# A change to a kernel

A Trainium2 kernel in raw Bass. Each change is traced through the code before it is run; then its result is given, and at the end why.

## The inputs

From the reference program:

~~~python
D_MODEL = 1024
BATCH = 1
SEQ = 512
DEPTH = 2
MIX_WIDTH = D_MODEL
CONV_A_WIDTH = MIX_WIDTH // 4
DIFF_WIDTH = MIX_WIDTH // 2
CONF_WIDTH = MIX_WIDTH - CONV_A_WIDTH - DIFF_WIDTH
N_DIFF_HEADS = 4
DIFF_HEAD_DIM = DIFF_WIDTH // (2 * N_DIFF_HEADS)
DIFF_V_DIM = 2 * DIFF_HEAD_DIM
SHORT_CONV_K = 3
CONF_CONV_K = 31
ROPE_THETA = 10000.0
Q_BLOCK = 128
FFN_HIDDEN = -(-8 * D_MODEL // (3 * 256)) * 256
RMS_EPS = 1e-6
LN_EPS = 1e-5
IN_SPLITS = [CONV_A_WIDTH, CONV_A_WIDTH, CONV_A_WIDTH,
             DIFF_WIDTH, DIFF_WIDTH, DIFF_WIDTH,
             2 * CONF_WIDTH]
IN_WIDTH = sum(IN_SPLITS)
DEPTH_2 = 1
CHUNK = 64
EPS = 1e-6
A_HEADS = 8
A_DK = 128
A_DV = 128
A_QK = A_HEADS * A_DK
A_VW = A_HEADS * A_DV
CONV_K = 4
A_CONV_CH = 2 * A_QK + A_VW
B_HEADS = 16
B_DH = 64
B_W = B_HEADS * B_DH
BAND_CHUNKS = 8
BAND_LEN = (BAND_CHUNKS + 1) * CHUNK
MAX_REL = 256
N_REL = (CHUNK - 1) + MAX_REL + 1
MEM_LEN = 256
M_HEADS = 4
M_DH = D_MODEL // M_HEADS
def setup_inputs(seed=0):
    out = dict(first_inputs(seed))
    for name, value in second_inputs(seed + 1).items():
        if name != "x":
            out[name + "_2"] = value
    return out
def setup_inputs(seed=0):
    import zlib
    import numpy as np
    out = dict(_drawn_inputs(seed))
    spreads = {}
    factors = {'glu_b': 4.56,
     'conf_ln_g': 4.948,
     'conf_ln_b': 4.841,
     'diff_subln_g': 3.403,
     'ffn_norm_g': 2.713,
     'norm_mix_2': 4.711,
     'head_norm_2': 8.0,
     'norm_xattn_2': 8.0,
     'norm_mem_2': 8.0,
     'norm_ffn_2': 15.004,
     'norm_final_2': 7.963}
    for name, (base, spread) in spreads.items():
        noise = np.random.default_rng([zlib.crc32(name.encode()), seed]).standard_normal(out[name].shape)
        drawn = base * np.exp(spread * noise) if base else spread * noise
        out[name] = __import__('jax').numpy.asarray(drawn.astype(out[name].dtype))
    for name, factor in factors.items():
        out[name] = (out[name] * factor).astype(out[name].dtype)
    return out
~~~

## The kernel

This version passes the check below. Parts that the changes do not touch are left out, as marked.

~~~python
import math
from contextlib import ExitStack
import numpy as np
import concourse.bass as bass
from concourse import mybir
F32 = mybir.dt.float32
F32R = mybir.dt.float32r
I32 = mybir.dt.int32
ALU = mybir.AluOpType
ACT = mybir.ActivationFunctionType
AX = mybir.AxisListType.X
P = 128
S = 512
# ... lines 14 to 17 left out
HALF = FC // 2
# ... lines 19 to 74 left out
def memory(nc, ctx):
# ... lines 76 to 86 left out
    def run(off, limit, *named):
        out = []
        for name, shape in named:
            t, off = at(name, shape, off, F32, limit)
            out.append(t)
        return out
    m.X = sb("X", [P, DC, S])
    m.HH = sb("HH", [P, DC, S], F32R)
    m.HL = sb("HL", [P, DC, S], F32R)
    m.WR = [sb(f"WR{i}", [P, 2048]) for i in range(2)]
    m.WH = [sb(f"WH{i}", [P, 2048], F32R) for i in range(2)]
    m.WL = [sb(f"WL{i}", [P, 2048], F32R) for i in range(2)]
    con_off = cur[0]
    m.CON = sb("CON", [P, NCON])
    lam_off = (cur[0] + VEC["lam0"] * 4 + 31) // 32 * 32
    m.VECS = sb("VECS", [P, NVEC + 8])
    m.RSTD = sb("RSTD", [P, S])
    m.RCOL = sb("RCOL", [P, 4])
    m.STAT = [sb(f"STAT{i}", [P, S]) for i in range(2)]
    m.SQ = [sb(f"SQ{i}", [P, S]) for i in range(2)]
    m.SMALL = sb("SMALL", [P, 256])
    m.NEWT = sb("NEWT", [P, 4])
    g0 = cur[0]
    b0 = end // 64 * 64 - 2 * HALF * S * 4
    m.BH, b1 = at("BH", [P, HALF, S], b0, F32R)
    m.BL, _ = at("BL", [P, HALF, S], b1, F32R)
    m.PB = [ctx.enter_context(nc.psum_tensor(f"PB{i}", [P, S], F32)) for i in range(8)]
    tail0, tail1 = b0 + 8 * S * 4, b1 + 8 * S * 4
    m.POSI, _ = at("POSI", [P, S], b0 + 10 * S * 4, I32)
    m.POSF, m.ANG, m.KF = run(tail1, end, ("POSF", [P, S]), ("ANG", [P, S]), ("KF", [P, S]))
    qr2, qr3 = at("qr2", [P, S], b0 + 10 * S * 4)[0], at("qr3", [P, S], b1 + 10 * S * 4)[0]
    m.COS, m.SIN = run(g0, b0, ("COS", [P, S]), ("SIN", [P, S]))
    g1 = g0 + 4096
    names = [("qr0", [P, S]), ("qr1", [P, S]), ("Q", [P, 4, S]), ("K", [P, 4, S]), ("VT", [P, 4, S]), ("cx", [P, 2 + S]),
             ("cp0", [P, 30 + S]), ("cp1", [P, 30 + S]), ("cc0", [P, S]), ("cc1", [P, S]), ("ct", [P, S]), ("sm", [P, 96]), ("rcos", [P, S])]
    names += [(f"pa{i}{n}", [P, S]) for i in range(3) for n in range(2)]
    m.qr0, m.qr1, m.Q, m.K, m.VT, m.cx, cp0, cp1, cc0, cc1, m.ct, m.sm, rcos, *pa = run(g1, b0, *names)
    pa += run(tail1, end, ("pa30", [P, S]), ("pa31", [P, S]))
    m.RCOS, m.RSIN, m.R2 = rcos, m.ct, rcos
    m.qr, m.cp, m.cc, m.cacc = (m.qr0, m.qr1, qr2, qr3), (cp0, cp1), (cc0, cc1), m.qr0
    m.pa = [pa[2 * i:2 * i + 2] for i in range(4)]
    m.ao = run(tail0, b1, ("ao0", [P, S]), ("ao1", [P, S]))
    m.ff1 = run(g1, b0, ("ff1a", [P, S]), ("ff1b", [P, S]), ("ff1c", [P, S]))
    m.ff2 = run(g0, b0, ("ff2a", [P, S]), ("ff2b", [P, S]), ("ff2c", [P, S]))
    m.S2, = run(g0 + 3 * 4096, b0, ("S2", [P, S]))
    d0 = g0 + 16512
    dn = [("O", [P, 8, S]), ("Rplace", [P, S]), ("idplace", [P, P]), ("UU", [P, 2, P]), ("SS", [P, 2, P]),
          ("RC", [P, 4, 4, 8]), ("l2c", [P, 8]), ("zc", [P, 8])]
    for g in range(2):
        dn += [(f"UT{g}", [P, 2, S]), (f"WT{g}", [P, 2, S]), (f"PT{g}", [P, 2, S]), (f"QD{g}", [P, 2, S]),
               (f"KD{g}", [P, 2, S]), (f"EL{g}", [P, 2, 8])]
    dn += [("ZZ1", [P, S]), ("ZZ", [P, S]), ("TT", [P, S]), ("YY", [P, S])]
    for i in range(2):
        dn += [(f"UM{i}", [P, S]), (f"bk{i}", [P, S]), (f"bv{i}", [P, S])]
    dn += [("z0", [P, S]), ("z1", [P, S]), ("DT", [P, S])]
    off, spot = d0, {}
    for name, shape in dn:
        spot[name] = off
        off += (int(np.prod(shape[1:])) * 4 + 31) // 32 * 32
    assert off <= end, off - end
    t = {name: at(name, shape, spot[name])[0] for name, shape in dn if not name.endswith("place")}
    m.O, m.RC, m.l2c, m.zc = (t[n] for n in ("O", "RC", "l2c", "zc"))
    causal = con_off + 4 * C_CAUS
    m.UU, m.SS = ([t[n], at(n + "1", [P, 2, P], causal + 1024 * i, F32, con_off + 4 * C_INCL)[0]] for i, n in enumerate(("UU", "SS")))
    m.UT, m.WT, m.PT, m.QD, m.KD, m.EL = ([t[f"{n}{g}"] for g in range(2)] for n in ("UT", "WT", "PT", "QD", "KD", "EL"))
    m.DT = t["DT"]
    m.ZZ = [t["ZZ"], t["ZZ1"]]
    m.TT = [t["TT"], at("TT1", [P, S], spot["Rplace"])[0]]
    m.YY = [t["YY"], at("YY1", [P, S], con_off + 4 * C_RST)[0]]
    m.UM, m.bk, m.bv, m.zs = ([t[f"{n}{i}"] for i in range(2)] for n in ("UM", "bk", "bv", "z"))
# ... lines 157 to 165 stand in the diff
    m.OH, _ = at("OH", [P, DC, S], spot["UT0"], F32R, spot["KD0"])
    mem_off = b0 - 8 * 256 * 4 - 1056
    m.MT, m.mr, m.mc = run(mem_off, b0, ("MT", [P, 8, 256]), ("mr", [P, 256]), ("mc", [P, 4]))
    m.ML, _ = at("ML", [P, 8, 256], mem_off, F32R)
    s0 = g0 + 16384
    names = []
    for i in range(2):
        names += [(f"QB{i}", [P, S]), (f"KB{i}", [P, S]), (f"VB{i}", [P, 4, 256])]
    names += [(f"b{n}{i}{j}", [P, S]) for i in range(2) for j in range(2) for n in "tp"]
    names += [("bsm", [P, 32])]
    t = dict(zip([n for n, _ in names], run(s0, mem_off, *names)))
    m.QB, m.KB, m.VB = ([t[f"{n}B{i}"] for i in range(2)] for n in "QKV")
    m.bt, m.bp = ([[t[f"b{n}{i}{j}"] for j in range(2)] for i in range(2)] for n in "tp")
    m.bsm = t["bsm"]
    bo0, = run(tail0, b1, ("bo0", [P, S]))
    bo1, = run(tail1, end, ("bo1", [P, S]))
    m.bo = (bo0, bo1)
    m.R1, = run(s0, mem_off, ("R1", [P, S]))
    m.SGB = m.X
    m.MH, kk0 = at("MH", [P, 8, 256], g0 + 8192, F32R)
    m.QX, = run(g0, g0 + 8192, ("QX", [P, 4, S]))
    names = [("KK", [P, 8, 256]), ("VV", [P, 2, D]), ("xsm", [P, 64])]
    for i in range(2):
        names += [(f"xp{i}", [P, 2, 256]), (f"xpt{i}", [P, 2, S])]
    t = dict(zip([n for n, _ in names], run(kk0, mem_off, *names)))
    m.KK, m.VV, m.xsm = t["KK"], t["VV"], t["xsm"]
    m.xp, m.xpt = ([t[f"{n}{i}"] for i in range(2)] for n in ("xp", "xpt"))
    xo0, = run(tail0, b1, ("xo0", [P, 2, S]))
    xo1, = run(tail1, end, ("xo1", [P, 2, S]))
    m.xo = (xo0, xo1)
    return m
KINDS = {
    "wload": (), "consts": (), "split": ("A:whi", "G:wlo"), "splitd": ("A:whi", "A:wneg"), "mm": (), "memload": (), "bias": ("G:bias",),
    "gain": ("A:hh", "V:hl"), "sq0": ("A:sq0",), "sq": ("A:sq", "V:acc"), "res": ("V:res",),
# ... lines 200 to 207 left out
    "score": (), "smax": ("V:smax0", "V:smax1"), "sexp": ("A:sexp",), "snorm": ("V:snorm",),
    "strans": ("A:strans",), "spv": ("A:spv",), "hnorm": ("V:hnorm",),
    "ffn": ("V:ff1", "A:ff2", "V:ff3", "V:ff"),
    "gg": ("V:gg",),
    "padz": ("V:padz",), "rs2": ("V:rcol", "V:c1"),
    "gates1": ("V:ab", "A:beta"), "soft1": ("V:dtb", "A:edt", "A:alog"), "soft2": ("V:udt", "A:ldt"), "soft3": (),
    "gates3": ("V:dcum", "V:rg", "V:rlast", "A:reg", "A:rdec"),
    "gates4": ("A:rct",), "gates5": ("A:rhi", "V:rlo"),
    "nt": ("V:nt",), "dq1": ("V:dq1",), "dq2": ("V:dq2",), "dq3": ("A:dq3",),
    "p1": ("A:p1q",), "p2": ("A:pks",), "peq": ("V:peq",), "prow": (), "p4": ("V:p4a", "V:p4", "A:pdec"), "p4n": ("V:pkn",), "p4d": ("V:pdn",),
    "p5": (), "p6": ("V:psq",), "p6v": ("A:pbv",),
    "p8": (), "p9": ("V:pbk", "A:pkd"), "p11": (), "p12": ("V:pum",), "p13": (),
    "p14": ("V:ppt",), "p15": ("V:pqd", "V:pel"),
    "i1": ("V:iz0", "V:iz"), "i2": ("A:it",), "i3": ("V:iy",), "i4": (),
    "i6z": ("V:izn",), "i7u": (), "i7w": (), "i8u": ("A:iut",), "i8w": ("A:iwt",),
    "c1": ("V:c1u",), "c2": (), "c3a": (), "c3": ("A:c3",), "c4": ("V:c4",),
    "za": ("V:za1",), "zact": ("A:za",), "zg": ("V:zg1", "V:zg"), "ga": ("V:ga1",), "gact": ("A:ga",), "ya": ("V:ya",),
    "bqin": ("V:bq",), "bkin": ("V:bkk",), "bvin": ("A:bv",), "bsc": ("V:bmax",), "bscore": (), "bexp": ("A:bexp",),
    "bnorm": ("V:bnorm",), "btrans": ("A:btrans",), "bpv": ("A:bpv",),
    "gb": ("V:gb1",), "gbact": ("A:gb",), "ysum": ("V:ys1", "V:ysum"), "yop": ("A:hh", "V:hl"),
    "mssq0": ("A:mssq0",), "mssq": ("A:mssq", "V:macc"), "mop": ("A:bh", "V:blv"),
    "mkin": ("V:mk",), "mvin": ("A:mv",), "mqin": ("V:mq",), "xscore": (), "xmax": ("V:xmax",), "xexp": ("A:xexp",), "xnorm": ("V:xnorm",),
    "xtrans": (), "xcopy": ("A:xc0", "A:xc1"), "xpv": ("A:xpv",),
    "finv": ("V:finv",), "out": (),
    "away": (), "back": (),
}
SHARED = {
    "rope_tab_v": "rt1 rt3 rt5", "rope_tab_a": "rt2 rt4", "lambda_v": "lam1 lam gg", "glu_v": "glu1 glu2 glu", "ln_v": "lnsub lnmul ssq2",
    "rotate_v": "rcos rsin rots rot", "short_v": "sh1 sh2 sh3 sh4a sh4", "smax_v": "smax0 smax1", "squares_a": "ssq ssqa ssqb",
    "ffn_v": "ff1 ff3 ff", "gates_v": "rcol c1 ab dtb udt dcum rg rlast rlo", "gates_a": "beta edt alog ldt reg rdec rct rhi",
    "conv_v": "dq1 dq2 padz", "prepare_a": "p1q pks pdec pbv pkd", "prepare_v": "peq pkn psq p4a p4 pdn pbk pum ppt pqd pel",
    "invert_v": "iz0 iz iy izn", "invert_a": "it iut iwt", "scan_v": "c1u c4", "zgate_v": "za1 zg1 zg",
    "band_in_v": "bq bkk", "ysum_v": "ys1 ysum", "xcopy_a": "xc0 xc1",
# ... lines 241 to 246 stand in the diff
    out = []
    for l in range(LAYERS):
        out += [(f"w_in{l}", i, 8, 256) for i in range(11)] + [(f"w_out{l}", i, 8, 256) for i in range(4)]
        for hf in range(2):
            out += [(f"w_gu{l}{hf}", i, 8, 256) for i in range(11)] + [(f"w_dn{l}{hf}", i, HALF, 128) for i in range(8)]
    out += [("ab2", 0, 8, 128)]
    qkv, za, ga = ([(n, i, 8, 256) for i in range(c)] for n, c in (("qkv2", 12), ("za2", 4), ("ga2", 4)))
    gb, mixed = iter([("gb2", i, 8, 256) for i in range(4)]), []
    for i, x in enumerate(qkv):
        mixed += [x] + [next(gb) for _ in range(GATES_AFTER.get(i + 1, 0))] + (za[0:1] if i == 8 else [])
    out += mixed + za[1:2] + ga[0:2] + za[2:3] + ga[2:4] + za[3:4]
    out += list(gb) + [("wa2", i, 8, 256) for i in range(4)]
    for i in range(8):
        out += [("qk2", i, 8, 256)]
        if i % 2 == 0:
            out += [("vb2", i // 2, 8, 256)]
    for n in ("wb2", "wo2"):
        out += [(n, i, 8, 256) for i in range(4)]
    out += [(n, i, 8, 256) for n, i in MEMORY_UNITS] + [("mo2", i, 8, 256) for i in range(4)]
    for hf in range(2):
        out += [(f"w_gu2{hf}", i, 8, 256) for i in range(11)] + [(f"w_dn2{hf}", i, HALF, 128) for i in range(8)]
    return out
def by_dma(unit):
    return unit[0] in ("w_in0", "w_in1") and unit[1] >= (4 if unit[0] == "w_in0" else 2)
ROUGH = {
    "score": [("T", 0.1, 0.43)], "smax": [("V", 0.3, 0.28)], "sexp": [("A", 0.7, 0.23)], "snorm": [("V", 0.5, 0.14)],
    "strans": [("T", 0.1, 0.11), ("A", 0.2, 0.12)], "spv": [("T", 0.1, 0.22), ("A", 0.3, 0)], "hnorm": [("V", 0.8, 0)],
    "ssq": [("A", 0.7, 0)], "ssq2": [("A", 1.3, 0), ("V", 0.8, 0)], "colsum": [("T", 0.9, 0)], "rsqrt": [("V", 2.3, 0)],
    "diag": [("V", 0.8, 0)], "spread": [("T", 0.9, 0)], "settle": [("A", 0.7, 0)], "opv": [("A", 0.7, 0), ("V", 0.7, 0)],
    "opg": [("A", 0.7, 0), ("G", 1.3, 0)], "tap": [("V", 0.8, 0)], "lnsum": [("T", 1.8, 0)], "lnsub": [("V", 1.5, 0)],
    "glu": [("V", 2.7, 0)], "lam": [("V", 0.9, 0)], "lnmul": [("V", 1.4, 0)], "lnact": [("A", 1.9, 0)], "scaled": [("V", 1.4, 0)], "r2": [("A", 0.6, 0)], "qkin": [("A", 0.6, 0)], "vin": [("A", 0.5, 0)],
    "rot": [("T", 0.9, 0), ("V", 1.5, 0)], "sh1": [("V", 0.9, 0)], "sh2": [("V", 0.8, 0)], "sh3": [("V", 2.2, 0)], "sh4": [("V", 1.5, 0)],
    "res": [("V", 0.7, 0)], "gain": [("A", 0.7, 0), ("V", 0.8, 0)], "sq0": [("A", 0.7, 0)], "sq": [("A", 0.7, 0), ("V", 0.8, 0)],
# ... lines 280 to 289 left out
    "ga": [("V", 0.7, 0)], "gact": [("A", 0.65, 0)], "gb": [("V", 0.7, 0)], "gbact": [("A", 0.65, 0)], "ya": [("V", 0.7, 0)], "bqin": [("V", 0.7, 0)], "bkin": [("V", 0.7, 0)], "bvin": [("A", 0.5, 0)],
# ... lines 291 to 297 left out
class Clock:
# ... lines 299 to 308 left out
    def run(self, engine, us, after):
        start = max(self.free[engine], after)
        self.free[engine] = start + us
        return self.free[engine]
class Room:
    def __init__(self, i):
        self.i, self.held, self.after, self.turn = i, False, [], 0
    def free(self, *after):
        self.after, self.held = list(after), False
# ... lines 318 to 335 left out
        self.b, self.after, self.n, self.time = room.i, after, None, 0.0
# ... lines 337 to 343 left out
class Order:
# ... lines 345 to 358 left out
    def pass_time(self, kind, key, given):
# ... lines 360 to 364 left out
        if kind == "mm":
# ... lines 366 to 368 left out
            t = ends["T"] = c.run("T", len(ks) * (1 if part else 2) * cols * 0.000445, t)
        if kind in ("split", "splitd"):
            t = c.known(self.unit_end[key[0] - 2].done) if key[0] >= 2 else 0.0
            ends["A"] = c.run("A", 2.0 if kind == "split" else 4.0, t)
            if kind == "split":
                ends["G"] = c.run("G", 6.3, ends["A"])
# ... lines 375 to 377 left out
        elif kind != "mm":
            n = key[-1] + 1 if kind in BY_BLOCK else 0
            for engine, fixed, each in ROUGH.get(kind, ()):
                t = ends[engine] = c.run(engine, fixed + each * n, t)
# ... lines 382 to 406 left out
        clock.lane, clock.weaving, before = it[0], it[1] > 0, clock.steps
# ... lines 408 to 429 left out
def order(m):
# ... lines 431 to 471 left out
    def opening(name, op, ks, early):
# ... lines 473 to 478 left out
        for n, (u, j) in enumerate(jobs):
# ... lines 480 to 483 left out
            for part in range(2):
                yield from span(u, j, part, 0, early, True, op=op, tile=tiles[n][1], mode="F", n=S, ks=ks)
        for (u, j), (room, t) in zip(jobs, tiles):
            for part in range(2):
                yield from span(u, j, part, early, len(ks), True, op=op, tile=t, mode="F", n=S, ks=ks)
# ... lines 489 to 494 left out
    def unit(name, op, mode="F", n=S, blocks=4, ks=None, fine=False, ring=None):
# ... lines 496 to 532 left out
    class Follow:
        def __init__(self, site, sums, gain=None):
            self.site, self.sums, self.gain = site, sums, gain
            self.op, self.toks = Operand(m.HH, m.HL, 8), [None] * len(sums)
# ... lines 537 to 542 left out
        def squares(self, c, x):
            for i, (acc, after, scale) in enumerate(self.sums):
                scale = scale(c) if scale else 1.0
                if c == 0:
                    step("sq0", self.site, i, acc=acc, x=x, after=after, scale=scale)
                    self.toks[i] = at("sq0", self.site, i)
                else:
                    q = sqring.take()
                    step("sq", self.site, i, c, acc=acc, x=x, q=q.i, after=q.after, scale=scale, prev=self.toks[i])
                    self.toks[i] = at("acc", self.site, i, c)
                    q.free(self.toks[i])
    def gained(site, op, c, gain, x):
        step("gain", site, c, gain=gain(c), x=x, after=hfree[0])
        op.hi[c], op.lo[c] = at("hh", site, c), at("hl", site, c)
# ... lines 557 to 560 left out
    def rsqrt(key, t, j0, n, col, scale, eps, after=(), sums=None, extra=None):
        step("rsqrt", *key, tile=t, j0=j0, n=n, col=col, scale=scale, eps=eps, after=after, sums=sums, extra=extra)
        return at("rsqrt", *key)
    def spread(key, room, col, nb, tok, after=()):
# ... lines 565 to 571 left out
    def settle(key, room, t, dst, nb, after=()):
# ... lines 573 to 596 left out
    def rnorm(key, srcs, toks, col, scale, eps, nb=4, after=(), sums=None, extra=None):
# ... lines 598 to 613 left out
        rc = rsqrt(key, t, 0, nb, col, scale, eps, after, sums, extra)
# ... lines 615 to 617 left out
    def residual(name, nunits, op, fo=None, ks=None, next_to=None, fine=False, early=None):
        toks = []
        for u in range(nunits - 1 if early else nunits):
            for x in opening(name, op, ks, early) if early and u == 0 else unit(name, op, ks=ks, fine=fine):
# ... lines 622 to 662 left out
    def block1(l, fo, then):
# ... lines 664 to 673 left out
        early = [abreast(w, xs)] if l == 0 else []
# ... lines 675 to 677 left out
        early.append(tiles)
        if l == 0:
            step("consts")
        for j in range(2):
            if j == len(early):
                it = unit(w, xs, ring=fbank)
                early.append([next(it), next(it)])
                drain(it)
            (room0, t0), (room1, t1) = early[j]
# ... lines 687 to 839 left out
        def mixed():
            hfree[0] = now("T")
            got["fo"] = follow(f"ffn{l}", gain_of(f"ffn_g{l}"))
            yield from residual(f"w_out{l}", 4, ys, got["fo"], ks=[0, 2, 3, 6, 7, 1, 4, 5], fine=True, early=5)
        weave(clock, lane(heads_in(0), heads_in(1), short_conv(), mixed()), 0.4, *lanes, (conv_taps(), FILTER_LEAD))
        return ffn(l, got["fo"], m.ff1, then)
    def deltanet(fo, res_toks):
# ... lines 847 to 854 left out
        def gates():
# ... lines 856 to 859 left out
            pe("colsum", "st", "two1", tile=t, src=m.S2, tok=fo.toks[1], nb=4, j0=4)
# ... lines 861 to 897 left out
        cfree = {n + str(i): f for n in "qkv" for i in range(2)}
# ... lines 899 to 929 left out
        def convolutions():
            for h in range(8):
                for j in range(3):
                    while (h, j) not in pad_of:
                        yield
                    yield from until((read[j], h - 2))
                    pd = pad_of[h, j]
                    for k in (3, 2, 1, 0):
                        step("dq2", h, j, k, pad=pd.i, tok=at("dq1", h, j), c_after=cfree["qkv"[j] + str(h % 2)])
# ... lines 939 to 942 left out
                    curved[j].add(h)
# ... lines 944 to 951 left out
        def curves_a():
            for c in range(DC):
                while c not in ga_in:
                    yield
                step("gact", c, tok=at("ga1", c))
# ... lines 957 to 959 left out
        def prepare(h):
# ... lines 961 to 981 left out
            yield from until((curved[0], h), (curved[2], h))
# ... lines 983 to 1017 left out
        def invert(h):
# ... lines 1019 to 1049 left out
            yield from until((prepared, h))
# ... lines 1051 to 1106 left out
        def gate(gi, which=(0, 1)):
# ... lines 1108 to 1114 left out
                room, t = yield from rnorm(("zn", h), [m.O[:, h, :]], [otok[h]], m.zc[:, 4 * j:4 * j + 4], 1.0 / P, 0.0,
                                           extra=m.SMALL[:, 192 + 4 * h:196 + 4 * h])
                yield
                step("zg", h, tile=t)
                room.free(at("zg1", h))
                z_after[j] = [at("zg", h)]
                otok[h] = at("zg", h)
                gated_heads.add(h)
                yield
        def gate_tiles(n):
            for _ in range(n):
                fr = now()
                itg = unit("ga2", xs, fine=True)
                for _ in range(2):
                    room, t = yield from tiles_of(itg)
                    c = len(ga_in)
                    ga_in.add(c)
                    step("ga", c, tile=t, after=fr)
                    room.free(at("ga1", c))
                    yield
                drain(itg)
        ready, prepared, inverted, scanned, gated, gated_heads = (set() for _ in range(6))
        curved, read = [set() for _ in "qkv"], [set() for _ in "qkv"]
        def until(*conditions):
            while not all(n < 0 or n in done for done, n in conditions):
                yield
        def due(*signals):
            while clock.known(list(signals)) > max(clock.lane, clock.free["T"]):
                yield
        def products():
            for h in range(8):
                yield from project(h)
                if h == 5:
                    yield from za_tiles(0)
# ... lines 1149 to 1156 stand in the diff
            yield from gate_tiles(2)
            yield from until((gated, 2))
            yield from za_tiles(3)
            yield from band_gate()
            c = 0
            for u in range(3):
                for x in opening("wa2", ys, list(range(8)), 6) if u == 0 else unit("wa2", ys, fine=True):
                    if x is None:
                        yield
                        continue
                    room, t = x
                    while c not in ga_out:
                        yield
                    step("ya", c, tile=t)
                    room.free(at("ya", c))
                    c += 1
                    yield
        def preparations():
            for h in range(8):
                yield from until((curved[1], h), (inverted, h - 2), (scanned, h // 2 - 2))
                yield from due(at("dq3", h, 1))
                yield from prepare(h)
                prepared.add(h)
        def inversions(i):
            for h in range(i, 8, 2):
                yield from until((ready, h))
                yield from invert(h)
                inverted.add(h)
        def scans():
            for g in range(4):
                yield from until((inverted, 2 * g), (inverted, 2 * g + 1))
                yield from scan(g)
                scanned.add(g)
        def gatings():
            for g in range(3):
                yield from until((scanned, g))
                yield from gate(g)
                gated.add(g)
            yield from until((scanned, 3))
            yield from gate(3, (0,))
        def last_gating():
            yield from until((scanned, 3))
            yield from gate(3, (1,))
        ys = Operand(m.OH, m.BL, 8)
        def operands():
            yield from until((scanned, 2), (inverted, 7))
            after = halves["store0"] + half_after[0] + half_after[1]
            for h in range(8):
                yield from until((gated_heads, h))
# ... lines 1206 to 1256 left out
        def together(kind, n, c, qb, j, after=()):
# ... lines 1258 to 1326 left out
    def gated_sum(xs, ys, f_mem):
# ... lines 1328 to 1334 left out
        out = Operand(m.HH, m.HL, 8)
        c = 0
        for u in range(4):
            for room, t in unit("wb2", ys):
                step("ysum", c, tile=t)
                room.free(at("ys1", c))
                step("yop", "y", c, after=hread)
                out.hi[c], out.lo[c] = at("hh", "y", c), at("hl", "y", c)
# ... lines 1343 to 1470 left out
    def follow_last():
        step("gg")
        return Follow("two", [(m.RSTD, now("V"), None), (m.S2, now(), gain_of("final_g"))], lambda c: m.SMALL[:, 48 + c:49 + c])
# ... lines 1474 to 1500 left out
        self.engine, self.sems, self.reached = engine, sems, {}
# ... lines 1502 to 1522 left out
def f32(ap):
    return ap.bitcast(F32)
# ... lines 1525 to 1530 left out
    PB = m.PB
# ... lines 1532 to 1779 left out
def scalar_program(nc, m, o, sems):
    a, at = nc.scalar, o.at
    ae = Waits(a, sems)
    PB = m.PB
    vec = lambda name, j=0: m.VECS[:, VEC[name] + j:VEC[name] + j + 1]
    norms = lambda h, j: m.SMALL[:, 64 + 16 * (h % 2) + 4 * j:68 + 16 * (h % 2) + 4 * j]
    for kind, key, w in o.steps:
        if kind in ("split", "splitd"):
# ... lines 1788 to 1792 left out
            a.activation(m.WH[u % 2][:, 0:n], m.WR[u % 2][:, 0:n], ACT.Copy).then_inc(sems["whi"], 1)
            if kind == "splitd":
                ae.wait_ge(*at("whi", u))
                a.activation(m.WL[u % 2][:, 0:n], f32(m.WH[u % 2][:, 0:n]), ACT.Copy, scale=-1.0).then_inc(sems["wneg"], 1)
# ... lines 1797 to 1799 left out
        elif kind == "gain":
# ... lines 1801 to 1807 left out
            a.activation(m.HH[:, c, :], m.X[:, c, :], ACT.Copy, scale=w["gain"]).then_inc(sems["hh"], 1)
        elif kind == "sq0":
            ae.wait_ge(*w["x"])
            ae.all(w["after"])
            a.activation(w["acc"][:], m.X[:, 0, :], ACT.Square, scale=w["scale"]).then_inc(sems["sq0"], 1)
        elif kind == "sq":
# ... lines 1814 to 1816 left out
            a.activation(m.SQ[w["q"]][:], m.X[:, c, :], ACT.Square, scale=w["scale"]).then_inc(sems["sq"], 1)
        elif kind in ("opv", "opg"):
# ... lines 1819 to 1821 left out
            a.activation(high[:, w["c"], :], w["src"], ACT.Copy).then_inc(sems["bh"], 1)
# ... lines 1823 to 1831 left out
        elif kind == "settle":
# ... lines 1833 to 1835 left out
            a.activation(w["dst"][:, 0:n], PB[w["tile"].b][:, 0:n], ACT.Copy).then_inc(sems["settle"], 1)
# ... lines 1837 to 1850 left out
        elif kind == "lnact":
            l, j = key
            ae.wait_ge(*at("lnmul", l))
            a.activation(m.cc[j][:], m.cc[j][:], ACT.Silu, bias=vec(f"ln_b{l}", j), scale=vec(f"ln_g{l}", j)).then_inc(sems["lnact"], 1)
        elif kind == "qkin":
# ... lines 1856 to 1858 left out
            a.activation(m.qr[w["q"]][:], PB[w["tile"].b][:], ACT.Copy, scale=0.125 if name == "q" else 1.0).then_inc(sems["qkin"], 1)
# ... lines 1860 to 1863 left out
        elif kind == "vin":
# ... lines 1865 to 1868 left out
            a.activation(m.VT[:, b, 256 * p:256 * p + 256], PB[w["tile"].b][:, 0:256], ACT.Copy, scale=m.RCOL[:, b:b + 1]).then_inc(sems["vin"], 1)
        elif kind == "sexp":
# ... lines 1871 to 1873 left out
            for j in range(2):
                ae.wait_ge(*at(f"smax{j}", *key))
                ins = a.activation(m.pa[i][j][:, 0:n], m.pa[i][j][:, 0:n], ACT.Exp, bias=m.sm[:, 16 * i + j:16 * i + j + 1], scale=-1.0,
                                   accum_out=sums[j])
            ins.then_inc(sems["sexp"], 1)
        elif kind == "strans":
# ... lines 1880 to 1882 left out
            a.activation(m.pa[w["i"]][1][:, 0:n], PB[w["tile"].b][:, 0:n], ACT.Copy).then_inc(sems["strans"], 1)
        elif kind == "spv":
# ... lines 1885 to 1887 left out
            a.activation(m.ao[h % 2][:, qb * P:(qb + 1) * P], PB[w["tile"].b][:, 0:P], ACT.Copy).then_inc(sems["spv"], 1)
# ... lines 1889 to 1907 left out
        elif kind == "gates4":
            ae.wait_ge(*w["tile"].done)
            a.activation(m.RC[:], PB[w["tile"].b][:].rearrange("p (b q r) -> p b q r", b=4, q=4)[:, :, :, 0:8], ACT.Copy).then_inc(sems["rct"], 1)
        elif kind == "gates5":
            ae.wait_ge(*at("rg"))
            a.activation(m.RHL[0:32, :], m.R[0:32, :], ACT.Copy)
            a.activation(m.RHL[64:96, :], m.R[64:96, :], ACT.Copy).then_inc(sems["rhi"], 1)
# ... lines 1915 to 1933 left out
        elif kind == "p6v":
            h, = key
            ae.wait_ge(*w["tile"].done)
            ae.wait_ge(*at("psq", h))
            ae.all(w["after"])
            for i in range(4):
                ins = a.activation(blk(m.bv[h % 2], i), blk(PB[w["tile"].b], i), ACT.Copy, scale=norms(h, 2)[:, i:i + 1])
            ins.then_inc(sems["pbv"], 1)
        elif kind == "p9":
            h, = key
            g = (h // 2) % 2
            ae.wait_ge(*at("pbk", h))
            ae.all(w["st_after"])
            for i in range(4):
                ins = a.activation(m.KD[g][:, h % 2, i * P:(i + 1) * P], blk(PB[w["tile"].b], i), ACT.Copy, scale=norms(h, 3)[:, i:i + 1])
            ins.then_inc(sems["pkd"], 1)
        elif kind == "i2":
            ae.wait_ge(*w["tile"].done)
            ae.all(w["after"])
            a.activation(m.TT[key[0] % 2][:], PB[w["tile"].b][:], ACT.Copy).then_inc(sems["it"], 1)
        elif kind in ("i8u", "i8w"):
            h, = key
            ae.wait_ge(*w["tile"].done)
            ae.all(w["after"])
            dst, name = (m.UT, "iut") if kind == "i8u" else (m.WT, "iwt")
            a.activation(dst[(h // 2) % 2][:, h % 2, :], PB[w["tile"].b][:], ACT.Copy).then_inc(sems[name], 1)
        elif kind == "c3":
            gi, pair = key
            ae.wait_ge(*w["tile"].done)
            ae.all(w["after"])
            a.activation(m.O[:, 2 * gi:2 * gi + 2, P * pair:P * pair + P], PB[w["tile"].b][:, 0:256].rearrange("p (h q) -> p h q", q=P),
                         ACT.Copy).then_inc(sems["c3"], 1)
        elif kind == "zact":
            h, = key
            ae.wait_ge(*at("za1", h))
            a.activation(m.zs[h % 2][:], m.zs[h % 2][:], ACT.Silu).then_inc(sems["za"], 1)
# ... lines 1970 to 1976 stand in the diff
            ae.all(w["after"])
            a.activation(m.VB[p % 2][:, j, :], PB[w["tile"].b][:, 0:256], ACT.Copy, scale=m.RCOL[:, j:j + 1]).then_inc(sems["bv"], 1)
        elif kind == "bexp":
            c, i, qb = key
            s0, n = 8 * (2 * i + w["j"]), P * (qb + 1)
            ae.wait_ge(*at("bmax", *key))
            a.activation(m.bp[i][w["j"]][:, 0:n], m.bp[i][w["j"]][:, 0:n], ACT.Exp, bias=m.bsm[:, s0:s0 + 1], scale=-1.0,
                         accum_out=m.bsm[:, s0 + 2:s0 + 3]).then_inc(sems["bexp"], 1)
        elif kind == "btrans":
            c, i, qb = key
            n = P * (qb + 1)
            ae.wait_ge(*w["tile"].done)
            a.activation(m.bp[i][w["j"]][:, 0:n], PB[w["tile"].b][:, 0:n], ACT.Copy).then_inc(sems["btrans"], 1)
        elif kind == "bpv":
            c, qb = key
            ae.wait_ge(*w["tiles"][0].done)
            ae.all(w["after"])
            a.activation(m.bo[c % 2][:, qb * P:(qb + 1) * P], PB[w["tiles"][0].b][:, 0:P], ACT.Copy).then_inc(sems["bpv"], 1)
        elif kind == "gbact":
            c, = key
            ae.wait_ge(*at("gb1", c))
            a.activation(m.SGB[:, c, :], m.SGB[:, c, :], ACT.Tanh, scale=0.5).then_inc(sems["gb"], 1)
        elif kind == "yop":
# ... lines 2000 to 2006 stand in the diff
            a.activation(m.mr[:], m.MT[:, 0, :], ACT.Square).then_inc(sems["mssq0"], 1)
        elif kind == "mssq":
            c, = key
            ae.all(w["after"])
            a.activation(m.SQ[w["q"]][:, 0:256], m.MT[:, c, :], ACT.Square).then_inc(sems["mssq"], 1)
        elif kind == "mop":
            _, c = key
            ae.wait_ge("memt", 16)
            ae.all(w["after"])
            a.activation(m.MH[:, c, :], m.MT[:, c, :], ACT.Copy, scale=vec("nmem2", c)).then_inc(sems["bh"], 1)
        elif kind == "mvin":
            u, j = key
            ae.wait_ge(*w["tile"].done)
            ae.wait_ge(*at("rsqrt", "mem"))
            ae.all(w["after"])
            a.activation(m.VV[:, j, 256 * u:256 * u + 256], PB[w["tile"].b][:, 0:256], ACT.Copy, scale=m.mc[:, j:j + 1]).then_inc(sems["mv"], 1)
        elif kind == "xexp":
            h, qb = key
            i, j = h % 2, qb % 2
            s0 = 32 * i + 16 * j
            ae.wait_ge(*at("xmax", *key))
            a.activation(m.xp[i][:, j, :], PB[w["tile"].b][:, 0:256], ACT.Exp, bias=m.xsm[:, s0 + 1:s0 + 2], scale=1.0 / 16,
                         accum_out=m.xsm[:, s0 + 2:s0 + 3]).then_inc(sems["xexp"], 1)
        elif kind == "xcopy":
            h, = key
            ae.wait_ge(*w["tiles"][1].done)
            ae.all(w["after"])
            for k, t in enumerate(w["tiles"]):
                a.activation(m.xpt[h % 2][:, k, :], PB[t.b][:], ACT.Copy).then_inc(sems[f"xc{k}"], 1)
        elif kind == "xpv":
            h, k = key
            ae.wait_ge(*w["tile"].done)
            ae.all(w["after"])
            a.activation(m.xo[h % 2][:, k, :], PB[w["tile"].b][:], ACT.Copy).then_inc(sems["xpv"], 1)
def vector_program(nc, m, o, sems):
# ... lines 2042 to 2044 left out
    PB = m.PB
# ... lines 2046 to 2051 left out
    def times_rstd(dst, t, name, bank_cols=S):
        ve.wait_ge(*t.done)
        v.tensor_tensor(dst, PB[t.b][:, 0:bank_cols], m.RSTD[:], ALU.mult).then_inc(sems[name], 1)
# ... lines 2055 to 2071 left out
    for kind, key, w in o.steps:
# ... lines 2073 to 2075 left out
        elif kind == "gain":
            site, c = key
            ve.wait_ge(*w["x"])
            ve.wait_ge(*at("hh", *key))
# ... lines 2080 to 2083 left out
            v.scalar_tensor_tensor(m.HL[:, c, :], m.X[:, c, :], w["gain"], f32(m.HH[:, c, :]), ALU.mult, ALU.subtract).then_inc(sems["hl"], 1)
# ... lines 2085 to 2089 left out
        elif kind == "opv":
            ve.wait_ge(*at("bh", *key))
            high = w["hi"] if "hi" in w else m.BH
            v.tensor_tensor(m.BL[:, w["c"], :], w["src"], f32(high[:, w["c"], :]), ALU.subtract).then_inc(sems["blv"], 1)
# ... lines 2094 to 2102 left out
        elif kind == "rsqrt":
# ... lines 2104 to 2108 left out
            if w["extra"] is not None:
                dv.link(v.scalar_tensor_tensor(x, bank[:, j0:j0 + n], w["scale"], w["extra"], ALU.mult, ALU.add))
            elif w["sums"] is None:
                dv.link(v.tensor_scalar(x, bank[:, j0:j0 + n], w["scale"], w["eps"], ALU.mult, ALU.add))
            else:
                dv.link(v.scalar_tensor_tensor(w["sums"], w["sums"], w["eps"], w["sums"], ALU.mult, ALU.mult))
                dv.wait()
                dv.link(v.scalar_tensor_tensor(x, bank[:, j0:j0 + n], w["scale"], w["sums"], ALU.mult, ALU.add))
# ... lines 2117 to 2124 left out
        elif kind == "angles":
# ... lines 2126 to 2136 left out
            dv.link(v.tensor_scalar(m.KF[:], m.KF[:], magic, None, ALU.subtract))
# ... lines 2138 to 2153 left out
        elif kind == "lam":
# ... lines 2155 to 2166 left out
            dv.link(v.tensor_tensor(sm[:, b + 4:b + 5], sm[:, b + 3:b + 4], sm[:, b + 2:b + 3], ALU.subtract))
# ... lines 2168 to 2170 left out
        elif kind == "glu":
# ... lines 2172 to 2176 left out
            times_rstd(cp[:, 30:30 + S], w["tiles"][0], "glu1")
            ve.all(w["ct_after"])
            times_rstd(m.ct[:], w["tiles"][1], "glu2")
# ... lines 2180 to 2238 left out
        elif kind == "sh4":
            l, j = key
            ve.all(w["after"])
            times_rstd(m.ct[:], w["tile"], "sh4a")
# ... lines 2243 to 2271 left out
        elif kind == "ffn":
# ... lines 2273 to 2275 left out
            times_rstd(s1[:], w["tiles"][0], "ff1")
            times_rstd(s2[:], w["tiles"][1], "ff3")
# ... lines 2278 to 2303 left out
        elif kind == "gates1":
            ve.wait_ge(*at("settle", "st", "two"))
            ve.all(w["after"])
            times_rstd(m.UM[0][:], w["tile"], "ab")
# ... lines 2308 to 2315 left out
        elif kind == "soft3":
            ve.wait_ge(*at("udt"))
            dv.link(v.scalar_tensor_tensor(m.ZZ[1][:], m.ZZ[0][:], -1.0, m.ZZ[1][:], ALU.add, ALU.subtract))
# ... lines 2319 to 2323 left out
            dv.link(v.tensor_tensor(m.YY[0][:], m.YY[0][:], m.ZZ[1][:], ALU.subtract))
            dv.wait()
            dv.link(v.tensor_scalar(m.YY[0][:], m.YY[0][:], m.SMALL[:, 41:42], None, ALU.mult))
        elif kind == "gates3":
# ... lines 2328 to 2332 left out
            v.tensor_tensor(chunked(m.bk[0][96:128, :]), last[:, :, 63:64].broadcast_to([32, 8, 64]), last, ALU.subtract).then_inc(sems["rlast"], 1)
        elif kind == "gates5":
# ... lines 2335 to 2337 left out
            dv.link(v.tensor_tensor(m.RHL[32:64, :], m.R[0:32, :], f32(m.RHL[0:32, :]), ALU.subtract))
            v.tensor_tensor(m.RHL[96:128, :], m.R[64:96, :], f32(m.RHL[64:96, :]), ALU.subtract).then_inc(sems["rlo"], 1)
# ... lines 2340 to 2344 left out
        elif kind == "dq1":
# ... lines 2346 to 2348 left out
            times_rstd(m.pad[w["pad"]][:, 3:3 + S], w["tile"], "dq1")
# ... lines 2350 to 2360 left out
        elif kind == "p4":
# ... lines 2362 to 2366 left out
            v.tensor_tensor(v4(bank[:]), v4(bank[:]), m.RC[:, :, 0, h:h + 1].broadcast_to([P, 4, P]), ALU.subtract).then_inc(sems["p4a"], 1)
# ... lines 2368 to 2426 left out
        elif kind == "i1":
# ... lines 2428 to 2433 left out
            v.tensor_tensor(z, over_blocks(ident), z, ALU.subtract).then_inc(sems["iz"], 1)
# ... lines 2435 to 2439 left out
        elif kind == "i6z":
            ve.wait_ge(*w["tile"].done)
            z = m.ZZ[key[0] % 2]
            v.tensor_tensor(z[:], z[:], PB[w["tile"].b][:], ALU.subtract).then_inc(sems["izn"], 1)
        elif kind == "c1":
            gi, n = key
            rows, bl = slice(64 * (n % 2), 64 * (n % 2) + 64), n // 2
            ve.wait_ge(*at("iut", 2 * gi + 1))
            ve.all(w["after"])
            if n == 0:
                v.tensor_copy(m.UU[0][rows, :, :], m.UT[gi % 2][rows, :, 0:P]).then_inc(sems["c1u"], 1)
                continue
            ve.wait_ge(*w["tile"].done)
            v.tensor_tensor(m.UU[bl % 2][rows, :, :], m.UT[gi % 2][rows, :, bl * P:(bl + 1) * P],
                            PB[w["tile"].b][rows, 0:256].rearrange("p (h q) -> p h q", q=P), ALU.subtract).then_inc(sems["c1u"], 1)
        elif kind == "c4":
            gi, n = key
            ve.wait_ge(*w["tile"].done)
            ve.wait_ge(*at("pel", 2 * gi + 1))
            old, new = m.SS[n % 2], m.SS[(n + 1) % 2]
            if n == 0:
                v.tensor_copy(new[:], PB[w["tile"].b][:, 0:256].rearrange("p (h q) -> p h q", q=P)).then_inc(sems["c4"], 1)
                continue
            for i in range(2):
                ins = v.scalar_tensor_tensor(new[:, i, :], old[:, i, :], m.EL[gi % 2][:, i, n:n + 1], blk(PB[w["tile"].b], i), ALU.mult, ALU.add)
            ins.then_inc(sems["c4"], 1)
        elif kind == "za":
            h, = key
            ve.all(w["after"])
            times_rstd(m.zs[h % 2][:], w["tile"], "za1")
        elif kind == "zg":
            h, = key
            ve.wait_ge(*w["tile"].done)
            v.scalar_tensor_tensor(m.O[:, h, :], m.O[:, h, :], vec("hn2"), PB[w["tile"].b][:], ALU.mult, ALU.mult).then_inc(sems["zg1"], 1)
            ve.wait_ge(*at("zg1", h))
            ve.wait_ge(*at("za", h))
            v.tensor_tensor(m.O[:, h, :], m.O[:, h, :], m.zs[h % 2][:], ALU.mult).then_inc(sems["zg"], 1)
# ... lines 2477 to 2488 stand in the diff
            ve.all(w["after"])
            v.scalar_tensor_tensor(m.QB[c % 2][:], PB[w["tile"].b][:], 0.125, m.RSTD[:], ALU.mult, ALU.mult).then_inc(sems["bq"], 1)
        elif kind == "bkin":
            c, = key
            times_rstd(m.KB[c % 2][:], w["tile"], "bkk")
        elif kind == "bsc":
            c, i, qb = key
            s0, n = 8 * (2 * i + w["j"]), P * (qb + 1)
            ve.wait_ge(*w["tile"].done)
            ve.wait_ge(*at("bias", c, i))
            ve.all(w["after"])
            v.tensor_tensor_reduce(m.bp[i][w["j"]][:, 0:n], PB[w["tile"].b][:, 0:n], m.bt[i][c % 2][:, 384 - qb * P:S], -1.0, 3.0e38, ALU.add, ALU.min,
                                   m.bsm[:, s0:s0 + 1]).then_inc(sems["bmax"], 1)
        elif kind == "bnorm":
            c, i, qb = key
            s0, n, p = 8 * (2 * i + w["j"]), P * (qb + 1), m.bp[i][w["j"]]
            ve.wait_ge(*at("bexp", *key))
            dv.link(v.reciprocal(m.bsm[:, s0 + 3:s0 + 4], m.bsm[:, s0 + 2:s0 + 3]))
            dv.wait()
            v.tensor_scalar(p[:, 0:n], p[:, 0:n], m.bsm[:, s0 + 3:s0 + 4], None, ALU.mult).then_inc(sems["bnorm"], 1)
        elif kind == "gb":
            c, = key
            ve.all(w["after"])
            ve.wait_ge("away", 16 * DC)
            times_rstd(m.SGB[:, c, :], w["tile"], "gb1")
        elif kind == "ysum":
            c, = key
            ve.wait_ge(*w["tile"].done)
# ... lines 2517 to 2527 stand in the diff
            ve.wait_ge(*at("mssq", c))
            v.tensor_tensor(m.mr[:], m.mr[:], m.SQ[w["q"]][:, 0:256], ALU.add).then_inc(sems["macc"], 1)
        elif kind == "mop":
            _, c = key
            ve.wait_ge(*at("bh", *key))
            v.scalar_tensor_tensor(m.ML[:, c, :], m.MT[:, c, :], vec("nmem2", c), f32(m.MH[:, c, :]), ALU.mult, ALU.subtract).then_inc(sems["blv"], 1)
        elif kind == "mkin":
            c, = key
            ve.wait_ge(*w["tile"].done)
            ve.wait_ge(*at("settle", "mem"))
            ve.all(w["after"])
            v.tensor_tensor(m.KK[:, c, :], PB[w["tile"].b][:, 0:256], m.mr[:], ALU.mult).then_inc(sems["mk"], 1)
        elif kind == "mqin":
            c, = key
            ve.wait_ge(*w["r"])
            ve.all(w["after"])
            times_rstd(m.QX[:, c % 4, :], w["tile"], "mq")
        elif kind == "xmax":
            h, qb = key
            s0 = 32 * (h % 2) + 16 * (qb % 2)
            ve.wait_ge(*w["tile"].done)
            ve.all(w["after"])
            dv.link(v.tensor_reduce(m.xsm[:, s0:s0 + 1], PB[w["tile"].b][:, 0:256], AX, ALU.max))
            dv.wait()
            v.tensor_scalar(m.xsm[:, s0 + 1:s0 + 2], m.xsm[:, s0:s0 + 1], -1.0 / 16, None, ALU.mult).then_inc(sems["xmax"], 1)
        elif kind == "xnorm":
            h, qb = key
            i, j = h % 2, qb % 2
            s0 = 32 * i + 16 * j
            ve.wait_ge(*at("xexp", *key))
            dv.link(v.reciprocal(m.xsm[:, s0 + 3:s0 + 4], m.xsm[:, s0 + 2:s0 + 3]))
            dv.wait()
            v.tensor_scalar(m.xp[i][:, j, :], m.xp[i][:, j, :], m.xsm[:, s0 + 3:s0 + 4], None, ALU.mult).then_inc(sems["xnorm"], 1)
# ... lines 2561 to 2564 left out
def gpsimd_program(nc, m, o, sems):
# ... lines 2566 to 2568 left out
    for kind, key, w in o.steps:
        if kind == "split":
# ... lines 2571 to 2573 left out
            for a in range(0, n, 256):
                part = slice(a, min(a + 256, n))
                ins = g.tensor_tensor(m.WL[u % 2][:, part], m.WR[u % 2][:, part], f32(m.WH[u % 2][:, part]), ALU.subtract)
# ... lines 2577 to 2585 left out
        elif kind == "opg":
            ge.wait_ge(*at("bh", *key))
            high = w["hi"] if "hi" in w else m.BH
            g.tensor_tensor(m.BL[:, w["c"], :], w["src"], f32(high[:, w["c"], :]), ALU.subtract).then_inc(sems["blg"], 1)
# ... lines 2590 to 2600 left out
def sync_program(nc, m, o, sems, d):
# ... lines 2602 to 2621 left out
    for kind, key, w in o.steps:
# ... lines 2623 to 2635 left out
        elif kind == "back":
            c, = key
            se.wait_ge("away", 16 * DC)
            se.wait_ge(*at("ysum", c))
# ... lines 2640 to 2654 left out
        sems = {n: ctx.enter_context(nc.semaphore(f"s_{n}")) for n in names}
# ... lines 2656 to 2742 left out
~~~

## The check

Each version is built for the chip and then run in the instruction-level simulator with its race detector on. The run must end, and the outputs must be finite and agree with the reference within bounds. A version can fail by a data race, a semaphore race, a deadlock, NaN or inf, wrong values, a read of memory that it has not written, or a refusal by the build. The simulator fills memory that was never written with NaN and refuses most reads of bytes that still belong to an earlier tile.

## Change 1, to the kernel above

~~~diff
--- before.py
+++ after.py
@@ -157,9 +157,8 @@
     m.R, _ = at("R", [P, S], spot["Rplace"])
     m.IDR, _ = at("IDr", [P, P], spot["idplace"], F32R)
     m.RHL, _ = at("RHLr", [P, S], lam_off, F32R)
-    early = [("pad0", [P, 3 + S]), ("pad1", [P, 3 + S])]
-    early += [(f"c{n}{i}", [P, S]) for i in range(2) for n in "qkv"]
-    pad0, pad1, *cs = run(g0, d0, *early)
+    early = [(f"c{n}{i}", [P, S]) for i in range(2) for n in "qkv"] + [("pad0", [P, 3 + S]), ("pad1", [P, 3 + S])]
+    *cs, pad0, pad1 = run(g0, d0, *early)
     m.pad = (pad0, pad1)
     m.cqkv = [cs[0:3], cs[3:6]]
     m.SGA, = run(g0, d0, ("SGA", [P, DC, S]))
@@ -241,6 +240,7 @@
 }
 SEMAPHORE = {name: shared for shared, names in SHARED.items() for name in names.split()}
 GATES_AFTER = {2: 1, 4: 1, 6: 1}
+SLOT = (0, 1, 2, 6, 3, 4, 5, 7)
 MEMORY_UNITS = [("mk2", 0), ("mk2", 1), ("mq2", 0), ("mk2", 2), ("mk2", 3), ("mq2", 1), ("mv2", 0), ("mv2", 1), ("mq2", 2), ("mq2", 3),
                 ("mv2", 2), ("mv2", 3)]
 def units():
@@ -1149,8 +1149,10 @@
                 if h == 7:
                     yield from until((gated, 0))
                     yield from za_tiles(1)
-            yield from until((prepared, 6), *((curved[j], 7) for j in range(3)))
-            yield from gate_tiles(2)
+            yield from until((prepared, 6))
+            yield from gate_tiles(1)
+            yield from until(*((curved[j], 7) for j in range(3)))
+            yield from gate_tiles(1)
             yield from until((gated, 1))
             yield from za_tiles(2)
             yield from until((prepared, 7))
@@ -1970,7 +1972,7 @@
         elif kind == "gact":
             c, = key
             ae.wait_ge(*at("ga1", c))
-            a.activation(m.SGA[:, c, :], m.SGA[:, c, :], ACT.Tanh, scale=0.5).then_inc(sems["ga"], 1)
+            a.activation(m.SGA[:, SLOT[c], :], m.SGA[:, SLOT[c], :], ACT.Tanh, scale=0.5).then_inc(sems["ga"], 1)
         elif kind == "bvin":
             p, j = key
             ae.wait_ge(*w["tile"].done)
@@ -2000,7 +2002,7 @@
             _, c = key
             ae.wait_ge(*at("ysum", c))
             ae.all(w["after"])
-            a.activation(m.HH[:, c, :], m.SGA[:, c, :], ACT.Copy, scale=0.5).then_inc(sems["hh"], 1)
+            a.activation(m.HH[:, c, :], m.SGA[:, SLOT[c], :], ACT.Copy, scale=0.5).then_inc(sems["hh"], 1)
         elif kind == "mssq0":
             ae.all(w["after"])
             ae.wait_ge("memt", 16)
@@ -2477,12 +2479,12 @@
         elif kind == "ga":
             c, = key
             ve.all(w["after"])
-            times_rstd(m.SGA[:, c, :], w["tile"], "ga1")
+            times_rstd(m.SGA[:, SLOT[c], :], w["tile"], "ga1")
         elif kind == "ya":
             c, = key
             ve.wait_ge(*w["tile"].done)
             ve.wait_ge(*at("ga", c))
-            v.scalar_tensor_tensor(m.SGA[:, c, :], m.SGA[:, c, :], 1.0, PB[w["tile"].b][:], ALU.add, ALU.mult).then_inc(sems["ya"], 1)
+            v.scalar_tensor_tensor(m.SGA[:, SLOT[c], :], m.SGA[:, SLOT[c], :], 1.0, PB[w["tile"].b][:], ALU.add, ALU.mult).then_inc(sems["ya"], 1)
         elif kind == "bqin":
             c, = key
             ve.wait_ge(*w["tile"].done)
@@ -2517,11 +2519,11 @@
             ve.wait_ge(*at("gb", c))
             v.scalar_tensor_tensor(m.SGB[:, c, :], m.SGB[:, c, :], 1.0, PB[w["tile"].b][:], ALU.add, ALU.mult).then_inc(sems["ys1"], 1)
             ve.wait_ge(*at("ys1", c))
-            v.tensor_tensor(m.SGA[:, c, :], m.SGA[:, c, :], m.SGB[:, c, :], ALU.add).then_inc(sems["ysum"], 1)
+            v.tensor_tensor(m.SGA[:, SLOT[c], :], m.SGA[:, SLOT[c], :], m.SGB[:, c, :], ALU.add).then_inc(sems["ysum"], 1)
         elif kind == "yop":
             _, c = key
             ve.wait_ge(*at("hh", *key))
-            v.scalar_tensor_tensor(m.HL[:, c, :], m.SGA[:, c, :], 0.5, f32(m.HH[:, c, :]), ALU.mult, ALU.subtract).then_inc(sems["hl"], 1)
+            v.scalar_tensor_tensor(m.HL[:, c, :], m.SGA[:, SLOT[c], :], 0.5, f32(m.HH[:, c, :]), ALU.mult, ALU.subtract).then_inc(sems["hl"], 1)
         elif kind == "mssq":
             c, = key
             ve.wait_ge(*w["prev"])
~~~

### Trace

1. The hunks in order.
- Layout: `run(g0, d0, *early)` now places `cq0 ck0 cv0 cq1 ck1 cv1 pad0 pad1`; before, the two pads came first.
- `SLOT = (0, 1, 2, 6, 3, 4, 5, 7)` is a new table.
- `products()`: `gate_tiles(2)` becomes two `gate_tiles(1)`. The first comes after `(prepared, 6)`, the second after `curved` 7 of all three.
- Scalar `gact`, `yop` and vector `ga`, `ya`, `ysum`, `yop`: the SGA index `c` becomes `SLOT[c]`. HH, HL and SGB keep `c`.

2. Bytes relative to g0. A `[P, S]` tile takes 2048 bytes and a pad takes 515*4 = 2060, padded to 2080 for a 32-byte start. New: cq0 0, ck0 2048, cv0 4096, cq1 6144, ck1 8192, cv1 10240, pad0 12288 to 14348, pad1 14368 to 16428. The limit is `d0 = g0 + 16512`, so it fits. Before: pad0 0, pad1 2080, cq0 4160, ck0 6208, cv0 8256, cq1 10304, ck1 12352, cv1 14400 to 16448. The unpacking `*cs, pad0, pad1` still gives six curves and two pads, so `cqkv` keeps its meaning.

3. Is SLOT a permutation? Its values 0 to 7 each occur once. SGA slot k lies at 2048k. Chunk 0 lands on cq0, 1 on ck0, 2 on cv0, 3 on 12288 to 14336 (pad0), 4 on cq1, 5 on ck1, 6 on cv1, and 7 on 14336 to 16384 (12 bytes of pad0, then pad1). Six instructions write or read SGA through chunk c, and all of them use SLOT for it. The values agree.

4. Can chunks 0 and 1 overwrite live data, since the wait for `curved` 7 is now later? The first `gate_tiles(1)` runs one 256-column unit, giving c = 0 and 1: cq0 and ck0. These belong to even heads, by `str(h % 2)` in `cfree`. Head 6 is the last even one. `preparations` requires `curved[1]` of h and `prepare` requires `curved[0]` and `curved[2]` of h, so head 6 is convolved before `prepared` gets 6. Head 7 writes cq1, ck1, cv1. `fr = now()` is taken after that, and `ve.all(w["after"])` waits on it. This closes.

5. Chunks 2 and 3: cv0 and pad0. The value path of head 6 ends in `p6v`, which copies the tile into `m.bv`. Its kind is a step of preparation, and `prepared` 6 has passed. Pad0 is read by `dq2`; all taps of head 7 have been issued once `curved[j]` holds 7 for every j, and the second `fr` is taken after that. This closes as far as the printed lines go.

6. Chunks 4 to 7 come after `(prepared, 7)`: cq1, ck1, cv1, pad1. All of those readers have been issued. The split does not change the order of units, because `gate_tiles` already opened one `unit("ga2")` per trip and `until` yields to the other lanes. `(curved, 7)` does not depend on the products that follow. No deadlock is visible.

7. What else lies in g0 to d0 before the curves and pads? `m.ff2` is at 0 to 6144. `m.S2, = run(g0 + 3 * 4096, b0, ...)` puts S2 at 12288 to 14336. Before the change that range met only the tail of cq1 and most of ck1, buffers of head 1. Now S2 has exactly the start address of pad0.

8. Who uses S2 on entry to the second program? `deltanet` receives `fo`, and `gates` issues `pe("colsum", "st", "two1", tile=t, src=m.S2, tok=fo.toks[1], nb=4, j0=4)`. So S2 carries the running squares, written by the `sq0` and `sq` steps of the preceding FFN, until TensorE reads it. The only wait named for that read is the last accumulation.

9. Is the bulk write of pad0 ordered after that read? `times_rstd(m.pad[w["pad"]][:, 3:3 + S], w["tile"], "dq1")` multiplies by RSTD. RSTD has to be settled first (gates1 names the settle `"st", "two"`), and the settle depends on the column sums. So dq1 probably follows the S2 read through the chain of data. The waits before dq1 are left out.

10. Columns 0 to 2 of each pad are not written by dq1; a kind `padz` (`"V:padz"`, in `conv_v`) writes them. It needs no RSTD and no column sum. In KINDS it stands right after `gg` and before `rs2` and `gates1`, which suggests it is issued at the opening of `deltanet`. Its step and its waits are left out.

11. Follow the consequence. Before, padz touched bytes 0 to 12 and 2080 to 2092, the ff2 range, so ordering it after the last FFN's reads was enough. Now it touches bytes 12288 to 12300, which are S2 columns 0, 1 and 2. A wait for earlier work orders it after the accumulations, but TensorE's later read of S2 waits only for `fo.toks[1]`. VectorE's zeroing and TensorE's read then have no semaphore between them, and the Trainium skill says the engines run in parallel and synchronize only through semaphores. If padz landed first, the sums of tokens 0 to 2 would also be gone. Issued before the squares instead, its zeros would be overwritten and the convolution edge would be wrong.

12. Could the later use of S2 in `follow_last` collide? It belongs to the last FFN, after SGA has been consumed into HH and HL by yop. That closes. MH at g0+8192 and QX at g0 now cover other chunks of SGA; their `after` waits are left out, and yop of all chunks comes before the memory products if those waits cover every chunk.

13. Weighing: the gate reordering and the renumbering hold. The weak place is pad0 on top of S2, while S2 is still to be read by colsum and padz depends on nothing that follows that read. The ordering line is unseen, so this is likely rather than certain. The forecast is a data race between padz and the S2 column sum; a pass would require padz to be issued behind that column sum.

Verdict before the run: it fails with a data race (chance of passing: 36 in 100).

### Result

The version failed with a data race.

~~~text
RaceCondition: Single-core race (core 0)
READ(S2_107) without proper synchronization with prior op WRITE(pad0_152) which is DVE instruction #946, but this READ is only synchronized with DVE instructions through #945.
Prior Instruction I-18879 : DVE Memset wait:S[s_wlo]>=91 out=[dt.float32@pad0_152_set:[[515, 128], [1, 3]]] mode=Const constant=0 
Current Instruction I-6863 :  PE Matmult wait:S[s_acc]>=42 out=[dt.float32@PB3_set+4:[[512, 128], [1, 1]]] in=[dt.float32@CON_58_set+128:[[2312, 128], [1, 1]], dt.float32@S2_107_set:[[512, 128], [1, 128]]] start_tensor_calc=False stop_tensor_calc=False tile_size=(128, 128) tile_position=(0, 0) 
~~~

## Trying a fix

Step 11 found it: PE's READ of S2_107 is synchronized through DVE #945, while I-18879, Memset #946, zeroes three columns of pad0_152 at g0+12288. S2 needs bytes outside both pad edges and `ff1`; g0+10240 to 12288 supplies them, keeping the new layout and `SLOT`.

~~~diff
--- before.py
+++ after.py
@@ -129,5 +129,5 @@
     m.ff1 = run(g1, b0, ("ff1a", [P, S]), ("ff1b", [P, S]), ("ff1c", [P, S]))
     m.ff2 = run(g0, b0, ("ff2a", [P, S]), ("ff2b", [P, S]), ("ff2c", [P, S]))
-    m.S2, = run(g0 + 3 * 4096, b0, ("S2", [P, S]))
+    m.S2, = run(g0 + 10240, b0, ("S2", [P, S]))
     d0 = g0 + 16512
     dn = [("O", [P, 8, S]), ("Rplace", [P, S]), ("idplace", [P, P]), ("UU", [P, 2, P]), ("SS", [P, 2, P]),
~~~

S2 now ends where pad0 starts and begins where `ff1` ends, so neither pad edge touches it. It shares bytes with cv1 of head 1, whose write follows the normalized projection, as cq1 and ck1 did before. In the last FFN it lies above `ff2`. The risk is a left-out wait: one for an earlier user of these bytes, or one before MH that names a single `yop` and no longer fits `SLOT`. A pass is more likely. Chance of passing: 77 in 100.

The patched version passed the check.

The run confirms that moving S2 to bytes 10240 to 12288 clears the reported pair and that no second fault shows; the patched version was not run on a chip. The patch cures the fault by separating the bytes. It adds no order and keeps both the new layout and `SLOT`, at the price of sharing cv1. The forecast's order before cv1's first write and its risk before MH both rest on left-out lines, so they are likely rather than read.

## Why change 1 failed

The rule that decides the case is behind the message's "proper synchronization": a write and a read of the same bytes on two engines must be ordered, in this kernel by semaphore waits, directly or through other engines. The skill overview agrees, since engines synchronize only through semaphores. The column sum waits for the accumulations and the memset for the weight split, so neither waits for the other.

In the earlier passing kernel the pads lay at g0 and g0 + 2080, clear of S2. There S2 met cq1 and ck1, whose values come later through dq1, which needs RSTD.

On a chip the unsynchronized access is a real hazard too: a memset that lands first removes the squares of tokens 0 to 2.

The trace in hindsight. Steps 7, 8, 10 and 11 decided it, and the pair they name is the reported one. Steps 10 and 11 rested on left-out lines for padz's place and waits. The message settles them: the memset follows the last accumulation and has no order with the column sum.

Step 12 is false where it treats "the later use of S2 in `follow_last`" as one that "belongs to the last FFN, after SGA has been consumed". `follow_last` returns `Follow("two", ...)` with S2 as its second sum, which matches the `fo.toks[1]` and `"two1"` of `gates`. It is the very use that collides.

Step 11 also errs where it takes "the ff2 range" as the tiles of the last FFN before `padz`: `block1` ends in `ffn(l, got["fo"], m.ff1, then)`, and ff1 lies at 4096 to 10240. The old pad edges lay clear of it, in the range of COS and SIN. The forecast does not rest on that.

The byte sums of steps 2, 3 and 7 recount correctly. Step 9's order for dq1 stays an inference. The patched version leans on the same kind of inference for cv1, and its run reported no race there.

To carry over. When tiles in an overlaid region are reordered, recompute each one's bytes against every other name placed there. For each new overlap, find the earliest write, including small edge memsets that depend on no data, and check that waits, direct or through other engines, order it after the last access of the name used before it.
